# A change to a kernel

A Trainium2 kernel in Tile for eight cores. Each change is traced through the code before it is run; then its result is given, and at the end why.

## The inputs

From the reference program:

~~~python
D_MODEL = 2048
BATCH = 1
SEQ = 256
DEPTH = 2
N_MIXERS = 2
N_ATTN = (DEPTH + 1) // 2
N_HGRN = DEPTH // 2
ATTN_HEAD_DIM = 64
ATTN_HEADS = D_MODEL // ATTN_HEAD_DIM
ATTN_KV_HEADS = ATTN_HEADS // 8
ATTN_GROUP = ATTN_HEADS // ATTN_KV_HEADS
WINDOW = 128
BLOCK = 128
ATTN_Q_DIM = ATTN_HEADS * ATTN_HEAD_DIM
ATTN_KV_DIM = ATTN_KV_HEADS * ATTN_HEAD_DIM
ATTN_IN_DIM = ATTN_Q_DIM + 2 * ATTN_KV_DIM
ATTN_SCALE = 1.0 / math.sqrt(ATTN_HEAD_DIM)
HGRN_EXPAND = 128
HGRN_HEADS = D_MODEL // HGRN_EXPAND
HGRN_DK = HGRN_EXPAND
HGRN_DV = D_MODEL // HGRN_HEADS
HGRN_FDIM = HGRN_HEADS * HGRN_DK
HGRN_IDIM = HGRN_HEADS * HGRN_DV
HGRN_IN_DIM = 2 * HGRN_FDIM + 2 * HGRN_IDIM
HGRN_SCALE = 1.0 / math.sqrt(HGRN_DK)
CHUNK = 64
D_FF = 4 * D_MODEL
N_MOD = 6
EPS = 1e-6
kernel_name = "hybrid_swa_hgrn2_block"
_first_inputs = setup_float32
_narrow_inputs = setup_float32
~~~

The reference program's inputs, by name, type and shape, before any split over the cores:

~~~text
x: bfloat16 [1, 256, 2048]
c: bfloat16 [1, 2048]
mod_w: bfloat16 [2, 2048, 12288]
mod_b: bfloat16 [2, 12288]
norm_mix: bfloat16 [2, 2048]
norm_mlp: bfloat16 [2, 2048]
attn_w_in: bfloat16 [1, 2048, 2560]
attn_w_out: bfloat16 [1, 2048, 2048]
attn_q_gain: bfloat16 [1, 64]
attn_k_gain: bfloat16 [1, 64]
attn_sinks: bfloat16 [1, 32]
hgrn_w_in: bfloat16 [1, 2048, 8192]
hgrn_w_out: bfloat16 [1, 2048, 2048]
hgrn_o_gain: bfloat16 [1, 16, 128]
hgrn_lb_logits: bfloat16 [2, 2048]
mlp_w1: bfloat16 [2, 2048, 8192]
mlp_w2: bfloat16 [2, 8192, 2048]
~~~

## The kernel

This version passes the check below. Parts that the changes do not touch are left out, as marked.

~~~python
import numpy as np
import ml_dtypes
import concourse.bass as bass
import concourse.tile as tile
from concourse import mybir
CORES = ("core_a", "core_b", "hbm")
F32 = mybir.dt.float32
BF = mybir.dt.bfloat16
AF = mybir.ActivationFunctionType
OP = mybir.AluOpType
AX = mybir.AxisListType
RING = 12
DEPTH = 4
GROUPS = [list(range(8))]
# ... lines 15 to 28 left out
def _const_tables():
    p = np.arange(128)[:, None]
    f = np.arange(128)[None, :]
    ident = (p == f).astype(np.float32)
    bd64 = ((p // 64) == (f // 64)).astype(np.float32) / 64.0
    dup = ((f % 64) == p).astype(np.float32)
    c128 = np.full((128, 128), 1.0 / 128.0, np.float32)
    cmask = (np.arange(64)[None, :] >= (p % 64)).astype(np.float32)
    same = np.where(f <= p, f - p, NEG).astype(np.float32)
    prev = np.where(f > p, f - p - 128, NEG).astype(np.float32)
    cb = np.concatenate([ident, bd64, dup, c128, np.ones((128, 128), np.float32)], axis=1)
    cf = np.concatenate([ident, same, prev, same, cmask], axis=1)
# ... lines 41 to 43 left out
def kernel(tc, ins, outs):
# ... lines 45 to 51 left out
    MS = mybir.EngineType
    with (
        tc.sbuf_pool(name="const", bufs=1) as C,
        tc.sbuf_pool(name="wts", bufs=RING) as W,
        tc.sbuf_pool(name="xch", bufs=1) as X,
        tc.sbuf_pool(name="work", bufs=2) as P,
        tc.psum_pool(name="mm", bufs=4) as PM,
        tc.psum_pool(name="aux", bufs=3) as PA,
        tc.psum_pool(name="small", bufs=1) as PS,
        tc.manual_schedule(engines={MS.PE, MS.SP}),
    ):
        pid = sp.partition_id()
        pid_a = act.partition_id()
        xf = X.tile([128, 2, 2048], BF, name="xf", tag="Y")
        xsrc = ins["x"][0].rearrange("(t p) c -> p t c", p=128)
        stream = []
        gate = []
        def wload(out, in_):
            d = sp.dma_start(out=out, in_=in_)
            while gate:
                tc.add_manual_dep(d.ins, gate.pop().ins.name, sync_dep, reason="exchange first")
            if len(stream) >= DEPTH:
                tc.add_manual_dep(d.ins, stream[-DEPTH].ins.name, sync_dep, reason="stream depth")
            stream.append(d)
# ... lines 76 to 86 stand in the diff
            act.dma_start(out=rows[j * 12:(j + 1) * 12, :], in_=mb[:, bass.ds(pid_a * 256 + j * 128, 128)])
        act.dma_start(out=rows[24:28, :], in_=ins["norm_mix"][:, :].rearrange("l (j p) -> (l j) p", p=128))
        act.dma_start(out=rows[28:32, :], in_=ins["norm_mlp"][:, :].rearrange("l (j p) -> (l j) p", p=128))
        x_tok = C.tile([128, 2, 256], BF, name="x_tok")
        act.dma_start(out=x_tok[:], in_=xsrc[:, :, bass.ds(pid_a * 256, 256)])
        slope = C.tile([128, 4], F32, name="slope")
        act.dma_start(out=slope[:], in_=sl_d[bass.ds(pid_a, 1), :].partition_broadcast(128))
        rows2 = C.tile([8, 128], BF, name="rows2")
        for i, nm in enumerate(("attn_q_gain", "attn_k_gain")):
            for hh in range(2):
                pool.dma_start(out=rows2[i:i + 1, hh * 64:(hh + 1) * 64], in_=ins[nm][:, :])
        pool.dma_start(out=rows2[2:4, :], in_=ins["hgrn_o_gain"][0])
        pool.dma_start(out=rows2[4:8, :], in_=ins["hgrn_lb_logits"][:, :].rearrange("l (j p) -> (l j) p", p=128))
        cf = C.tile([128, 576], F32, name="cf")
        pool.dma_start(out=cf[:], in_=cf_d[:, :])
        ident_f, negd, cmask = cf[:, 0:128], cf[:, 128:512], cf[:, 512:576]
        sink_b = C.tile([128, 4], BF, name="sink_b")
        pool.dma_start(out=sink_b[:], in_=ins["attn_sinks"][:, :].partition_broadcast(128))
        live = {}
        def kp(src):
            return src.rearrange("(k p) n -> p k n", p=128)
        def load(nm):
            t = W.tile([128, 4096], BF, name="w", tag="w")
            kind = nm[0]
            if kind == "kv":
# ... lines 112 to 115 left out
                        wload(v[:, k0:k0 + 8, i * 64:(i + 1) * 64], src[:, k0:k0 + 8, :])
                live[nm] = v
                return
            if kind == "w2":
                v = t[:].rearrange("p (m n) -> p m n", m=8)
                src = ins["mlp_w2"][nm[1], :, nm[2] * 512:(nm[2] + 1) * 512].rearrange("(m p) n -> p m n", p=128)
                n = 2
            else:
                v = t[:].rearrange("p (k n) -> p k n", k=16)
                n = 4
                if kind == "mod":
                    src = ins["mod_w"][nm[1], :, bass.ds(pid * 256 + nm[2] * 2048, 256)].rearrange("(p j) n -> p j n", j=16)
                elif kind == "q":
                    src = kp(ins["attn_w_in"][0, :, bass.ds(pid * 256, 256)])
                elif kind == "wo":
                    src = kp(ins["attn_w_out" if nm[1] == 0 else "hgrn_w_out"][0])
                elif kind == "w1":
                    src = kp(ins["mlp_w1"][nm[1], :, nm[2] * 256:(nm[2] + 1) * 256])
                elif kind == "h":
                    src = kp(ins["hgrn_w_in"][0, :, bass.ds(pid * 256 + nm[1] * 2048, 256)])
# ... lines 136 to 142 stand in the diff
        order += [("w1", 1, i) for i in range(4)] + [("mod", 1, 5)] + [("w2", 1, i) for i in range(4)]
        pending = list(order)
        def feed(n, after=None):
            if after is not None:
# ... lines 147 to 154 stand in the diff
        act.activation(e[:], c_sb[:], AF.Exp, scale=-1.0)
        dve.tensor_scalar(e[:], e[:], 1.0, None, OP.add)
        dve.reciprocal(e[:], e[:])
# ... lines 158 to 166 stand in the diff
            mw = live.pop(("mod", l, g))
            ps = PS.tile([128, 2], F32, name="gv", tag="gv")
            for nt in range(2):
                for j in range(16):
                    pe.matmul(ps[:, nt:nt + 1], mw[:, j, nt * 128:(nt + 1) * 128], cond[:, j:j + 1], start=(j == 0), stop=(j == 15))
            dve.tensor_tensor(modv[l][:, g, :], ps[:], mbv[:, l * 6 + g, :], OP.add)
        def gain_for(l, sc_g, nrow):
            a = P.tile([128, 2], F32, name="again", tag="again")
            dve.scalar_tensor_tensor(a[:], modv[l][:, sc_g, :], 1.0, prm[:, nrow:nrow + 2], OP.add, OP.mult)
            return a
        def rstd_from(ss):
            act.activation(ss[:], ss[:], AF.Ln, scale=1.0 / 2048.0, bias=eps[:])
            act.activation(ss[:], ss[:], AF.Exp, scale=-0.5)
            dg = P.tile([128, 2, 128], F32, name="dg", tag="dg")
            for t in range(2):
                dve.tensor_scalar(dg[:, t, :], ident_f, ss[:, t:t + 1], None, OP.mult)
            ps = PA.tile([128, 256], F32, name="rps", tag="aux")
            pe.matmul(ps[:], ones_f[:], dg[:].rearrange("p a b -> p (a b)"), start=True, stop=True)
            r = P.tile([128, 256], F32, name="rstd", tag="rstd")
            act.copy(r[:], ps[:])
            return r
        def make_rstd(SS):
            ss = P.tile([128, 2], F32, name="ss", tag="ss")
            dve.tensor_reduce(ss[:], SS[:].rearrange("p r (j t) -> p t r j", j=2), AX.XY, OP.add)
# ... lines 191 to 196 stand in the diff
        ssq = P.tile([128, 4], F32, name="ssq", tag="ssq")
        for t in range(2):
            for q in range(2):
                tb = PM.tile([128, 8, 128], BF, name="tb", tag="mm")
                for i in range(8):
# ... lines 202 to 207 stand in the diff
            tpx = PA.tile([128, 2, 128], BF, name="tpx", tag="aux")
            for j in range(2):
                pe.transpose(tpx[:, j, :], x_tok[:, t, j * 128:(j + 1) * 128], ident)
            act.copy(xT[:, :, t * 128:(t + 1) * 128], tpx[:])
        U = X.tile([128, 2, 8, 258], BF, name="U", tag="U")
        AG0 = C.tile([128, 8, 2], F32, name="AG0")
        SH0 = C.tile([128, 8, 2], BF, name="SH0")
        with tc.collective(replica_groups=GROUPS, shared_outs=[AG0[:], SH0[:]], sems=2) as cc:
# ... lines 216 to 237 stand in the diff
        qkg = C.tile([128, 1], F32, name="qkg")
        dve.tensor_scalar(qkg[:], prm[:, 32:33], prm[:, 33:34], 0.125, OP.mult, OP.mult)
        ogain = prm[:, 34:36]
        sink = C.tile([128, 4], F32, name="sink")
        dve.tensor_copy(sink[:], sink_b[:])
        bias = C.tile([128, 4, 384], F32, name="bias")
        sbs = C.tile([128, 4, 386], F32, name="sbs")
        for h in range(4):
            for col in (128, 385):
                dve.tensor_copy(sbs[:, h, col:col + 1], sink[:, h:h + 1])
            dve.tensor_scalar(bias[:, h, :], negd, slope[:, h:h + 1], None, OP.mult)
        rstd = rstd_from(ss0)
        lbm = C.tile([128, 2], F32, name="lbm")
        dve.tensor_tensor(lbm[:], prm[:, 36:38], prm[:, 38:40], OP.max)
        lb2 = C.tile([128, 2, 2], F32, name="lb2")
        for l in range(2):
            dve.tensor_tensor(lb2[:, l, :], prm[:, 36 + 2 * l:38 + 2 * l], lbm[:], OP.subtract)
        act.activation(lb2[:], lb2[:], AF.Exp)
        lbs = C.tile([128, 2], F32, name="lbs")
        dve.tensor_tensor(lbs[:], lb2[:, 0, :], lb2[:, 1, :], OP.add)
        dve.reciprocal(lbs[:], lbs[:])
        lb = C.tile([128, 2], F32, name="lb")
# ... lines 260 to 265 stand in the diff
        am = C.tile([128, 4, 128], BF, name="am")
        dve.memset(am[:], 0.0)
        def proj(U, views, mid=None):
            pss = [PM.tile([128, 512], F32, name="mmps", tag="mm") for _ in views]
            out = None
            for j in range(2):
                for ps, w in zip(pss, views):
                    for R in range(8):
                        pe.matmul(ps[:, 0:257], w[:, R * 2 + j, :], U[:, j, R, 0:257], start=(j == 0 and R == 0), stop=(j == 1 and R == 7))
            if mid is not None:
                out = mid()
            return (pss, out) if mid is not None else pss
        def lin(ps, rstd, out, op1=None, s1=None):
            t = P.tile([128, 256], F32, name="lt", tag="lt")
            dve.tensor_tensor(t[:], ps[:, 0:256], rstd[:], OP.mult)
            if op1 is None:
# ... lines 282 to 289 stand in the diff
            sq = P.tile([128, 256], BF, name="sqh", tag=sqtag)
            act.activation(sq[:], src, AF.Square)
            ms = PA.tile([128, 256], F32, name="ms", tag="aux")
            pe.matmul(ms[:], avg, sq[:], start=True, stop=True)
            rq = P.tile([128, 256], F32, name="rq", tag="rq")
            act.activation(rq[:], ms[:], AF.Ln, bias=eps[:])
            act.activation(rq[:], rq[:], AF.Exp, scale=-0.5)
            return rq
        class Send:
            def __init__(self, cc, sems, U, SS, l, sh_g, a, gate, xT, nfeed):
                self.nfeed = nfeed
                self.cc, self.sems, self.U, self.SS, self.a, self.xT = cc, sems, U, SS, a, xT
                self.gate = gate
                self.ga = P.tile([128, 2], F32, name="ga", tag="ga")
                dve.tensor_tensor(self.ga[:], a[:], gate, OP.mult)
                self.xa = P.tile([128, 2, 256], F32, name="xa", tag="xa", bufs=1)
                self.pay = []
                for j in range(2):
                    act.activation(self.xa[:, j, :], xT[:, j, :], AF.Copy, scale=a[:, j:j + 1])
                    pay = P.tile([128, 258], BF, name="pay", tag="pay")
                    dve.tensor_copy(pay[:, 256:258], modv[l][:, sh_g, j:j + 1].to_broadcast([128, 2]))
                    self.pay.append(pay)
                self.ssp = PA.tile([128, 2, 2], F32, name="ssp", tag="aux")
                self.xn = P.tile([128, 2, 256], F32, name="xT", tag="xT")
                self.inc = []
                self.sq = []
            def piece(self, j, ps):
                pay = self.pay[j]
                dve.scalar_tensor_tensor(pay[:, 0:256], ps[:, 0:256], self.ga[:, j:j + 1], self.xa[:, j, :], OP.mult, OP.add)
                self.inc.append(self.cc.remote_dma_broadcast_einops(self.U[:, j], pay[:], remote_sem=self.sems[j], repeat="R p f -> S p R f"))
                dve.scalar_tensor_tensor(self.xn[:, j, :], ps[:, 0:256], self.gate[:, j:j + 1], self.xT[:, j, :], OP.mult, OP.add)
                sq = P.tile([128, 256], BF, name="sq", tag="sq")
                act.activation(sq[:], self.xn[:, j, :], AF.Square)
                self.sq.append(sq)
            def sums(self, j):
                for t in range(2):
                    pe.matmul(self.ssp[:, j, t:t + 1], self.sq[j][:, t * 128:(t + 1) * 128], ones_b[:, 0:1], start=True, stop=True)
            def finish(self):
                ssb = P.tile([128, 2, 2], F32, name="ssb", tag="ssb")
                dve.tensor_copy(ssb[:], self.ssp[:])
                inc = self.cc.remote_dma_broadcast_einops(self.SS[:], ssb[:].rearrange("p a b -> p (a b)"), remote_sem=self.sems[2], repeat="R p f -> S p R f")
                feed(self.nfeed, self.cc.last_trigger)
                for j in range(2):
                    self.cc.wait_inc(self.sems[j], self.inc[j], acquire=[self.U[:, j]])
                self.cc.wait_inc(self.sems[2], inc, acquire=[self.SS[:]])
                return self.xn
        def new_U():
            U = X.tile([128, 2, 8, 258], BF, name="U", tag="U")
            SS = X.tile([128, 8, 4], F32, name="SS", tag="SS", bufs=2)
            return U, SS
        def out_proj_send(cc, O, l, xT, nrow, U, SS, nfeed):
            w = take(("wo", l))
            snd = Send(cc, cc.sems[2:5], U, SS, l, 3, gain_for(l, 4, nrow), modv[l][:, 2, :], xT, nfeed)
            pss = [PM.tile([128, 512], F32, name="mmps", tag="mm") for _ in range(2)]
            for j in range(2):
                for jt in range(2):
                    for R in range(8):
                        pe.matmul(pss[jt][:, 0:256], w[:, R * 2 + j, jt * 128:(jt + 1) * 128], O[:, j, R, :], start=(j == 0 and R == 0), stop=(j == 1 and R == 7))
# ... lines 348 to 354 stand in the diff
            rstd = None
            for i in range(4):
                v = split128(take(("w1", l, i)))
                if i == 0:
                    pss, rstd = proj(U, v, lambda: make_rstd(SS))
                else:
                    pss = proj(U, v)
                for h, ps in enumerate(pss):
                    t = P.tile([128, 256], F32, name="mt", tag="mt")
                    lin(ps, rstd, t[:], OP.max, 0.0)
                    act.activation(a[:, 2 * i + h, :], t[:], AF.Square)
            return a
        O = X.tile([128, 2, 8, 256], BF, name="O", tag="O")
        Un, SS = None, None
        qn = C.tile([128, 2, 256], BF, name="qn")
# ... lines 370 to 389 stand in the diff
        kps = PA.tile([128, 256], F32, name="kps", tag="aux")
        pe.matmul(kps[:], dup[0:64, :], kv[0:64, :], start=True, stop=True)
        act.copy(kd[:], kps[:])
        dve.scalar_tensor_tensor(qn[:, 0, :], ts[1][:], qkg[:], rqs[0 + 1][:], OP.mult, OP.mult)
        rq = inv_norm(ts[2][:], bd64, "sq")
        dve.scalar_tensor_tensor(qn[:, 1, :], ts[2][:], qkg[:], rq[:], OP.mult, OP.mult)
        vps = PA.tile([128, 2, 64], BF, name="vps", tag="aux")
        for tt in range(2):
            pe.transpose(vps[:, tt, :], kv[64:128, tt * 128:(tt + 1) * 128], ident[64:128, 64:128])
        dve.tensor_copy(vt[:], vps[:])
        Un, SS = new_U()
        with tc.collective(replica_groups=GROUPS, shared_outs=[O[:], Un[:], SS[:]], sems=5) as cc:
            S = []
            for h in range(4):
                b0 = (h % 2) * 64
                sps = PM.tile([128, 384], F32, name="sps", tag="mm")
                pe.matmul(sps[:, 0:128], qn[b0:b0 + 64, h // 2, 0:128], kd[b0:b0 + 64, 0:128], start=True, stop=True)
                pe.matmul(sps[:, 128:384], qn[b0:b0 + 64, h // 2, 128:256], kd[b0:b0 + 64, 0:256], start=True, stop=True)
                S.append(sps)
            gemv(0, 2)
            segs = ((0, 128, 0), (128, 384, 129))
            probs = []
            for h in range(4):
# ... lines 413 to 417 left out
                for i, (lo, hi, c0) in enumerate(segs):
                    dve.tensor_tensor_reduce(sb[:, c0:c0 + hi - lo], S[h][:, lo:hi], bias[:, h, lo:hi], 1.0, sink[:, h:h + 1], OP.add, OP.max, mx[:, i:i + 1])
                dve.tensor_scalar(nm[:], mx[:], -1.0, None, OP.mult)
                for i, (lo, hi, c0) in enumerate(segs):
                    act.activation(pb[:, c0:c0 + hi - lo + 1], sb[:, c0:c0 + hi - lo + 1], AF.Exp, bias=nm[:, i:i + 1], accum_out=sm[:, i:i + 1])
                dve.reciprocal(sm[:], sm[:])
                for i, (lo, hi, c0) in enumerate(segs):
                    dve.tensor_scalar(pb[:, c0:c0 + hi - lo], pb[:, c0:c0 + hi - lo], sm[:, i:i + 1], None, OP.mult)
                probs.append(pb)
            incs = []
            ops = PM.tile([128, 2, 256], F32, name="ops", tag="mm")
            pt_sb = {}
            def flip(h):
                pt = PA.tile([128, 384], BF, name="pt", tag="aux")
                for i in range(3):
                    c0 = i * 128 + (i > 0)
                    pe.transpose(pt[:, i * 128:(i + 1) * 128], probs[h][:, c0:c0 + 128], ident)
                pts = P.tile([128, 384], BF, name="pts", tag="pts")
                (act.copy if h % 2 else dve.tensor_copy)(pts[:], pt[:])
                pt_sb[h] = pts
            def values(h):
                j, b0 = h // 2, (h % 2) * 64
                pts = pt_sb[h]
                pe.matmul(ops[b0:b0 + 64, j, 0:128], vt[:, 0, :], pts[:, 0:128], start=True, stop=True)
                pe.matmul(ops[b0:b0 + 64, j, 128:256], vt[:, 0, :], pts[:, 128:256], start=True, stop=False)
                pe.matmul(ops[b0:b0 + 64, j, 128:256], vt[:, 1, :], pts[:, 256:384], start=False, stop=True)
                if h % 2:
# ... lines 445 to 464 stand in the diff
        hid = mlp_hidden(U, SS, 0)
        Z = X.tile([128, 2, 8, 256], BF, name="Z", tag="O")
        Y = X.tile([128, 2, 8, 256], BF, name="Y", tag="Y")
        Un, SS = new_U()
# ... lines 469 to 476 stand in the diff
                            pe.matmul(ps[:, s * 256:(s + 1) * 256], w2[q][:, m, s * 256 + j * 128:s * 256 + (j + 1) * 128], hid[:, m, :], start=(m == 0), stop=(m == 7))
                    dst = Y[:, j, 2 * q:2 * q + 2, :].rearrange("p a b -> p (a b)")
                    if q % 2:
                        act.copy(dst, ps[:])
                    else:
                        dve.tensor_copy(dst, ps[:])
                incs.append(cc.remote_dma_broadcast_einops(Z[:, j], Y[:, j], remote_sem=cc.sems[j], rearrange="R p S f -> S p R f"))
            feed(1, cc.last_trigger)
            gemv(0, 5)
# ... lines 486 to 511 stand in the diff
            ps = PA.tile([128, 2, 2, 128], BF, name="trp", tag="aux")
            for tt in range(2):
# ... lines 514 to 558 stand in the diff
                for i in range(2):
# ... lines 560 to 598 stand in the diff
                    for c in (2 * tt, 2 * tt + 1):
# ... lines 600 to 615 stand in the diff
        U = Un
        hid = mlp_hidden(U, SS, 1)
        gemv(1, 5)
        dg = P.tile([128, 2, 128], F32, name="dg", tag="dg")
        for j in range(2):
            dve.tensor_scalar(dg[:, j, :], ident_f, modv[1][:, 5, j:j + 1], None, OP.mult)
        gps = PA.tile([128, 256], F32, name="rps", tag="aux")
        xtk = P.tile([128, 2, 256], F32, name="xtk", tag="xa", bufs=1)
        xpss = []
        for t in range(2):
            xps = PA.tile([128, 2, 128], F32, name="xps", tag="aux")
            for j in range(2):
                pe.transpose(xps[:, j, :], xT[:, j, t * 128:(t + 1) * 128], ident_f)
            act.copy(xtk[:, t, :], xps[:].rearrange("p a b -> p (a b)"))
        Z = X.tile([128, 2, 2, 8, 128], BF, name="Z", tag="O")
        Y = X.tile([128, 2, 2, 8, 128], BF, name="Y", tag="Y")
        Fo = X.tile([128, 2, 2, 8, 128], BF, name="Fo", tag="U")
        g2 = P.tile([128, 256], F32, name="g2", tag="rstd")
        out = outs[0][0].rearrange("(t p) (r s c) -> t s p r c", p=128, r=8, s=2)
        with tc.collective(replica_groups=GROUPS, shared_outs=[Z[:], Fo[:]], sems=8) as cc:
            w2 = [take(("w2", 1, q)) for q in range(4)]
            incs = {}
            def block(t, s, qs):
                ps = PM.tile([128, 512], F32, name="mmps", tag="mm")
                for i, q in enumerate(qs):
                    for m in range(8):
                        pe.matmul(ps[:, i * 256:(i + 1) * 256], hid[:, m, t * 128:(t + 1) * 128], w2[q][:, m, :].rearrange("p (r s c) -> p r s c", r=2, s=2)[:, :, s, :], start=(m == 0), stop=(m == 7))
                dst = Y[:, t, s, 2 * qs[0]:2 * qs[0] + 4, :].rearrange("p a b -> p (a b)")
                (dve.tensor_copy if qs[0] else act.copy)(dst, ps[:])
            def scatter(i, t, s):
                incs[i] = cc.remote_dma_broadcast_einops(Z[:, t, s], Y[:, t, s], remote_sem=cc.sems[i], rearrange="R p S f -> S p R f")
            def gather(i, t, s):
                cc.wait_inc(cc.sems[i], incs[i], acquire=[Z[:, t, s]])
                ps = fold(Z[:, t, s])
                xo = P.tile([128, 128], F32, name="xo", tag="xo")
                dve.tensor_tensor(xo[:], ps[:, 0:128], g2[:, s * 128:(s + 1) * 128], OP.mult)
                xb = P.tile([128, 128], BF, name="xb", tag="xb")
                dve.tensor_tensor(xb[:], xo[:], xtk[:, t, s * 128:(s + 1) * 128], OP.add)
                inc = cc.remote_dma_broadcast_einops(Fo[:, t, s], xb[:], remote_sem=cc.sems[4 + i], repeat="R p f -> S p R f")
                cc.wait_inc(cc.sems[4 + i], inc, acquire=[Fo[:, t, s]])
                act.dma_start(out=out[t, s], in_=Fo[:, t, s])
            pieces = [(0, 0), (0, 1), (1, 0), (1, 1)]
            for i, (t, s) in enumerate(pieces):
                block(t, s, (0, 1))
                if i == 0:
                    pe.matmul(gps[:], ones_f[:], dg[:].rearrange("p a b -> p (a b)"), start=True, stop=True)
                    act.copy(g2[:], gps[:])
# ... lines 663 to 668 left out
~~~

## The check

Each version is built for the chip and then run in the instruction-level simulator with its race detector on. The run must end, and the outputs must be finite and agree with the reference within bounds. A version can fail by a data race, a semaphore race, a deadlock, NaN or inf, wrong values, a read of memory that it has not written, or a refusal by the build. The simulator fills memory that was never written with NaN and refuses most reads of bytes that still belong to an earlier tile. Tile gives a tile its slot at its first write; tiles of one tag take their slots in the order in which the code first writes them, while other ready work may be reordered; a deadlock over slots is found when the kernel is built.

## Change 1, to the kernel above

~~~diff
--- before.py
+++ after.py
@@ -76,11 +76,18 @@
         for t in range(2):
             for q in range(2):
                 wload(xf[:, t, q * 1024:(q + 1) * 1024], xsrc[:, t, q * 1024:(q + 1) * 1024])
+        wm = C.tile([128, 512], BF, name="wm")
+        dve.memset(wm[:], 0.0)
+        def warm(n):
+            ps = PS.tile([128, 512], F32, name="warm", tag="gv")
+            for _ in range(n):
+                pe.matmul(ps[:], wm[:, 0:128], wm[:], start=True, stop=True)
         c_sb = C.tile([128, 16], BF, name="c_sb")
         act.dma_start(out=c_sb[:], in_=ins["c"][:, :].rearrange("o (p j) -> p (o j)", p=128))
         cb = C.tile([128, 640], BF, name="cb")
         act.dma_start(out=cb[:], in_=cb_d[:, :])
         ident, bd64, dup, c128, ones_b = (cb[:, i * 128:(i + 1) * 128] for i in range(5))
+        act.preload_act_table_set("natural_log_exp_and_others")
         rows = C.tile([32, 128], BF, name="rows")
         mb = ins["mod_b"][:, :].rearrange("l (g c) -> (l g) c", g=6)
         for j in range(2):
@@ -136,7 +143,7 @@
             for i in range(4):
                 wload(v[:, n * i:n * i + n, :], src[:, n * i:n * i + n, :])
             live[nm] = v
-        order = [("mod", 0, 1), ("kv",), ("mod", 0, 0), ("q",), ("mod", 0, 2), ("wo", 0), ("mod", 0, 4), ("mod", 0, 3)]
+        order = [("mod", 0, 1), ("kv",), ("q",), ("mod", 0, 0), ("mod", 0, 2), ("wo", 0), ("mod", 0, 4), ("mod", 0, 3)]
         order += [("w1", 0, i) for i in range(4)] + [("w2", 0, i) for i in range(4)]
         order += [("mod", 0, 5), ("mod", 1, 1), ("mod", 1, 0)]
         order += [("h", 1), ("h", 2), ("h", 0), ("h", 3), ("mod", 1, 2), ("wo", 1), ("mod", 1, 4), ("mod", 1, 3)]
@@ -147,8 +154,7 @@
                 gate.append(after)
             for _ in range(n):
                 load(pending.pop(0))
-        feed(8)
-        act.preload_act_table_set("natural_log_exp_and_others")
+        feed(4)
         eps = C.tile([128, 1], F32, name="eps")
         dve.memset(eps[:], EPS)
         e = C.tile([128, 16], F32, name="c_e")
@@ -158,9 +164,7 @@
         cond = C.tile([128, 16], BF, name="cond")
         dve.tensor_tensor(cond[:], e[:], c_sb[:], OP.mult)
         prm = C.tile([128, 40], F32, name="prm")
-        tp = PA.tile([128, 32], BF, name="tp", tag="aux")
-        pe.transpose(tp[:], rows[:], ident[0:32, 0:32])
-        dve.tensor_copy(prm[:, 0:32], tp[:])
+        warm(6)
         mbv = prm[:, 0:24].rearrange("p (j lg) -> p lg j", j=2)
         modv = [C.tile([128, 6, 2], F32, name=f"modv{l}") for l in range(2)]
         def gemv(l, g):
@@ -191,6 +195,8 @@
             return rstd_from(ss)
         ones_f = C.tile([128, 128], F32, name="ones_f")
         dve.memset(ones_f[:], 1.0)
+        def split128(v):
+            return [v[:, :, i * 128:(i + 1) * 128] for i in range(v.shape[2] // 128)]
         xr = X.tile([128, 16, 256], BF, name="xr", tag="O")
         junk = P.tile([128, 2048], BF, name="junk", tag="hid", bufs=1)
         ss0 = P.tile([128, 2], F32, name="ss", tag="ss")
@@ -202,6 +208,9 @@
                     pe.transpose(tb[:, i, :], xf[:, t, (q * 8 + i) * 128:(q * 8 + i + 1) * 128], ident)
                 dve.tensor_copy(xr[:, q * 8:(q + 1) * 8, t * 128:(t + 1) * 128], tb[:])
                 act.activation(junk[:, q * 1024:(q + 1) * 1024], xf[:, t, q * 1024:(q + 1) * 1024], AF.Square, accum_out=ssq[:, 2 * t + q:2 * t + q + 1])
+        tp = PA.tile([128, 32], BF, name="tp", tag="aux")
+        pe.transpose(tp[:], rows[:], ident[0:32, 0:32])
+        dve.tensor_copy(prm[:, 0:32], tp[:])
         dve.tensor_tensor(ss0[:], ssq[:].rearrange("p (t q) -> p t q", q=2)[:, :, 0], ssq[:].rearrange("p (t q) -> p t q", q=2)[:, :, 1], OP.add)
         xT = P.tile([128, 2, 256], F32, name="xT", tag="xT")
         for t in range(2):
@@ -216,22 +225,28 @@
             gemv(0, 1)
             a0 = gain_for(0, 1, 24)
             inc = cc.remote_dma_broadcast_einops(AG0[:], a0[:], remote_sem=cc.sems[0], repeat="R p f -> S p R f")
-            kv_ps = PM.tile([128, 512], F32, name="mmps", tag="mm")
             wkv = live.pop(("kv",))
+            qw = split128(live.pop(("q",)))
             cc.wait_inc(cc.sems[0], inc, acquire=[AG0[:]])
+            warm(6)
             for R in range(8):
                 for j in range(2):
                     dve.tensor_scalar(U[:, j, R, 0:256], xr[:, R * 2 + j, :], AG0[:, R, j:j + 1], None, OP.mult)
-            for k in range(16):
-                pe.matmul(kv_ps[:, 0:256], wkv[:, k, :], U[:, k % 2, k // 2, 0:256], start=(k == 0), stop=(k == 15))
+            p_ps = []
+            for w in [wkv] + qw:
+                ps = PM.tile([128, 512], F32, name="mmps", tag="mm")
+                for k in range(16):
+                    pe.matmul(ps[:, 0:256], w[:, k, :], U[:, k % 2, k // 2, 0:256], start=(k == 0), stop=(k == 15))
+                p_ps.append(ps)
             gemv(0, 0)
             sh0 = C.tile([128, 2], BF, name="sh0")
             dve.tensor_copy(sh0[:], modv[0][:, 0, :])
             inc1 = cc.remote_dma_broadcast_einops(SH0[:], sh0[:], remote_sem=cc.sems[1], repeat="R p f -> S p R f")
+            feed(4, cc.last_trigger)
             cc.wait_inc(cc.sems[1], inc1, acquire=[SH0[:]])
-        def bias_col(ps, w):
+        def bias_col(col, w):
             for k in range(16):
-                pe.matmul(ps[:, 256:257], w[:, k, :], SH0[:, k // 2, k % 2:k % 2 + 1], start=(k == 0), stop=(k == 15))
+                pe.matmul(b_ps[:, col:col + 1], w[:, k, :], SH0[:, k // 2, k % 2:k % 2 + 1], start=(k == 0), stop=(k == 15))
         tp2 = PA.tile([128, 8], BF, name="tp2", tag="aux")
         pe.transpose(tp2[:], rows2[:], ident[0:8, 0:8])
         dve.tensor_copy(prm[:, 32:40], tp2[:])
@@ -260,6 +275,9 @@
         dve.tensor_tensor(lb[:], lb2[:, 1, :], lbs[:], OP.mult)
         oml = C.tile([128, 2], F32, name="oml")
         dve.tensor_scalar(oml[:], lb[:], -1.0, 1.0, OP.mult, OP.add)
+        lnoml = C.tile([128, 2], F32, name="lnoml")
+        dve.tensor_scalar(lnoml[:], oml[:], 1e-37, None, OP.max)
+        act.activation(lnoml[:], lnoml[:], AF.Ln)
         rst = C.tile([128, 512], BF, name="rst")
         dve.memset(rst[:], 1.0)
         dve.memset(rst[:].rearrange("p (a b) -> p a b", b=64)[:, :, 0:1], 0.0)
@@ -282,8 +300,6 @@
                 dve.tensor_scalar(out, t[:], ps[:, 256:257], None, OP.add)
             else:
                 dve.tensor_scalar(out, t[:], ps[:, 256:257], s1, OP.add, op1)
-        def split128(v):
-            return [v[:, :, i * 128:(i + 1) * 128] for i in range(v.shape[2] // 128)]
         def take(nm):
             return live.pop(nm)
         def inv_norm(src, avg, sqtag):
@@ -348,7 +364,9 @@
                     if j == 1:
                         snd.piece(jt, pss[jt])
             for j in range(2):
+                warm(2)
                 snd.sums(j)
+            warm(3)
             return snd.finish()
         def mlp_hidden(U, SS, l):
             a = P.tile([128, 8, 256], BF, name="hid", tag="hid", bufs=1)
@@ -370,20 +388,17 @@
         kv = C.tile([128, 256], BF, name="kv")
         kd = C.tile([128, 256], BF, name="kd")
         vt = C.tile([128, 2, 64], BF, name="vt")
-        qw = split128(take(("q",)))
-        q_ps = [PM.tile([128, 512], F32, name="mmps", tag="mm") for _ in range(2)]
-        for half in range(2):
-            for ps, w in zip(q_ps, qw):
-                for k in range(half * 8, half * 8 + 8):
-                    pe.matmul(ps[:, 0:256], w[:, k, :], U[:, k % 2, k // 2, 0:256], start=(k == 0), stop=(k == 15))
-        bias_col(kv_ps, wkv)
-        for ps, w in zip(q_ps, qw):
-            bias_col(ps, w)
+        warm(4)
+        b_ps = PA.tile([128, 3], F32, name="b_ps", tag="aux")
+        for i, w in enumerate([wkv] + qw):
+            bias_col(i, w)
         ts = []
-        for ps in [kv_ps] + q_ps:
+        for i, ps in enumerate(p_ps):
             t = P.tile([128, 256], F32, name="qt", tag="qt", bufs=3)
-            lin(ps, rstd, t[:])
+            dve.tensor_tensor(t[:], ps[:, 0:256], rstd[:], OP.mult)
             ts.append(t)
+        for i in range(3):
+            dve.tensor_scalar(ts[i][:], ts[i][:], b_ps[:, i:i + 1], None, OP.add)
         rqs = [inv_norm(ts[0][:], bd64, "sq"), inv_norm(ts[1][:], bd64, "sq")]
         dve.tensor_tensor(kv[0:64, :], ts[0][0:64, :], rqs[0][0:64, :], OP.mult)
         dve.tensor_copy(kv[64:128, :], ts[0][64:128, :])
@@ -445,20 +460,24 @@
                     oT = P.tile([128, 256], BF, name="oT", tag="oT")
                     dve.tensor_copy(oT[:], ops[:, j, :])
                     incs.append(cc.remote_dma_broadcast_einops(O[:, j], oT[:], remote_sem=cc.sems[j], repeat="R p f -> S p R f"))
+            warm(2)
+            gemv(0, 4)
+            warm(2)
             flip(0)
             for h in range(4):
                 if h < 3:
                     flip(h + 1)
+                warm(2)
                 values(h)
+            gemv(0, 3)
+            warm(4)
             feed(2, cc.last_trigger)
-            gemv(0, 4)
-            gemv(0, 3)
             for j in range(2):
                 cc.wait_inc(cc.sems[j], incs[j], acquire=[O[:, j]])
             xT = out_proj_send(cc, O, 0, xT, 28, Un, SS, 10)
         U = Un
         def fold(src):
-            ps = PM.tile([128, 512], F32, name="mmps", tag="mm")
+            ps = PA.tile([128, 256], F32, name="fps", tag="aux")
             for R in range(8):
                 pe.matmul(ps[:, 0:src.shape[2]], ident, src[:, R, :], start=(R == 0), stop=(R == 7))
             return ps
@@ -469,8 +488,12 @@
         with tc.collective(replica_groups=GROUPS, shared_outs=[Z[:], Un[:], SS[:]], sems=5) as cc:
             w2 = [take(("w2", 0, q)) for q in range(4)]
             incs = []
+            folds = []
             for j in range(2):
                 for q in range(4):
+                    if j == 1 and q == 3:
+                        cc.wait_inc(cc.sems[0], incs[0], acquire=[Z[:, 0]])
+                        folds.append(fold(Z[:, 0]))
                     ps = PM.tile([128, 512], F32, name="mmps", tag="mm")
                     for s in range(2):
                         for m in range(8):
@@ -486,26 +509,28 @@
             gemv(1, 1)
             gemv(1, 0)
             snd = Send(cc, cc.sems[2:5], Un, SS, 1, 0, gain_for(1, 1, 26), modv[0][:, 5, :], xT, 7)
+            snd.piece(0, folds[0])
+            cc.wait_inc(cc.sems[1], incs[1], acquire=[Z[:, 1]])
+            snd.piece(1, fold(Z[:, 1]))
             for j in range(2):
-                cc.wait_inc(cc.sems[j], incs[j], acquire=[Z[:, j]])
-                snd.piece(j, fold(Z[:, j]))
-            for j in range(2):
+                warm(2)
                 snd.sums(j)
+            warm(3)
             xT = snd.finish()
         U = Un
         O = X.tile([128, 2, 8, 256], BF, name="O", tag="O")
         def hw(nm, dt):
             return P.tile([128, 512], dt, name=nm, tag=nm, bufs=1)
-        zf, zq, zg, bc, d1, t1, t2 = (hw(n, F32) for n in ("zf", "zq", "zg", "hb", "hd", "ht1", "ht2"))
+        zf, zq, zg, bc, d1, t1, t2, lf = (hw(n, F32) for n in ("zf", "zq", "zg", "hb", "hd", "ht1", "ht2", "hlf"))
         ke, kl, qe, qb, sg, eb, ed = (hw(n, BF) for n in ("ke", "kl", "qe", "qb", "sg", "eb", "ed"))
         vT = P.tile([128, 2, 256], BF, name="vT", tag="vT", bufs=1)
         dec = P.tile([128, 8], F32, name="dec", tag="dec", bufs=1)
         vtok = P.tile([128, 2, 2, 128], BF, name="vtok", tag="vtok", bufs=1)
         kltok = P.tile([128, 2, 2, 128], BF, name="kltok", tag="kltok", bufs=1)
-        def ch(t):
-            return t[:].rearrange("p (n s) -> p n s", s=64)
-        def last(t, i):
-            return ch(t)[:, :, i:i + 1].to_broadcast([128, 8, 64])
+        def ch(t, h):
+            return t[:, hs(h)].rearrange("p (n s) -> p n s", s=64)
+        def last(t, h, i):
+            return ch(t, h)[:, :, i:i + 1].to_broadcast([128, 4, 64])
         def hs(h):
             return slice(h * 256, (h + 1) * 256)
         def tr(dst, src):
@@ -514,45 +539,76 @@
                 for h in range(2):
                     pe.transpose(ps[:, tt, h, :], src[:, h, tt * 128:(tt + 1) * 128], ident)
             act.copy(dst[:], ps[:])
-        pss, rstd = proj(U, split128(take(("h", 1))), lambda: make_rstd(SS))
-        for h in range(2):
-            lin(pss[h], rstd, zf[:, hs(h)], OP.max, -43.0)
-        act.activation(t1[:], zf[:], AF.Exp, scale=-1.0)
-        for h in range(2):
+        def forget(h):
+            act.activation(t1[:, hs(h)], zf[:, hs(h)], AF.Exp, scale=-1.0)
             act.activation(t2[:, hs(h)], t1[:, hs(h)], AF.Ln, scale=lb[:, h:h + 1], bias=1.0)
-        act.activation(t1[:], t1[:], AF.Ln, bias=1.0)
-        dve.tensor_tensor(t2[:], t2[:], t1[:], OP.subtract)
-        dve.tensor_tensor_scan(bc[:], rst[:], t2[:], 0.0, OP.mult, OP.add)
-        dve.tensor_tensor(zf[:], zf[:], t1[:], OP.add)
-        dve.tensor_tensor(zf[:], zf[:], bc[:], OP.add)
-        act.activation(dec[:], ch(bc)[:, :, 63], AF.Exp)
-        dve.tensor_tensor(ch(t1), last(bc, 63), ch(zf), OP.subtract)
-        dve.tensor_tensor(ch(t2), last(bc, 31), ch(zf), OP.subtract)
-        act.activation(kl[:], t1[:], AF.Exp)
-        act.activation(ke[:], t2[:], AF.Exp)
-        dve.tensor_tensor(ch(d1), ch(bc), last(bc, 31), OP.subtract)
-        act.activation(ed[:], d1[:], AF.Exp)
-        act.activation(eb[:], bc[:], AF.Exp)
-        for h in range(2):
-            for t in (kl, ke):
-                dve.tensor_scalar(t[:, hs(h)], t[:, hs(h)], oml[:, h:h + 1], None, OP.mult)
-        def sigmoid(z, s, t):
+            act.activation(t1[:, hs(h)], t1[:, hs(h)], AF.Ln, bias=1.0)
+        def decay(h):
+            dve.tensor_tensor(lf[:, hs(h)], t2[:, hs(h)], t1[:, hs(h)], OP.subtract)
+            dve.scalar_tensor_tensor(zf[:, hs(h)], zf[:, hs(h)], lnoml[:, h:h + 1], t1[:, hs(h)], OP.subtract, OP.add)
+            dve.tensor_tensor_scan(bc[:, hs(h)], rst[:, hs(h)], lf[:, hs(h)], 0.0, OP.mult, OP.add)
+            act.activation(dec[:, h * 4:h * 4 + 4], ch(bc, h)[:, :, 63], AF.Exp)
+            act.activation(eb[:, hs(h)], bc[:, hs(h)], AF.Exp)
+        def keys(h):
+            dve.tensor_tensor(zf[:, hs(h)], zf[:, hs(h)], bc[:, hs(h)], OP.add)
+            dve.tensor_tensor(ch(t2, h), last(bc, h, 31), ch(zf, h), OP.subtract)
+            act.activation(ke[:, hs(h)], t2[:, hs(h)], AF.Exp)
+            dve.tensor_tensor(ch(t1, h), last(bc, h, 63), ch(zf, h), OP.subtract)
+            act.activation(kl[:, hs(h)], t1[:, hs(h)], AF.Exp)
+            dve.tensor_tensor(ch(d1, h), ch(bc, h), last(bc, h, 31), OP.subtract)
+            act.activation(ed[:, hs(h)], d1[:, hs(h)], AF.Exp)
+        def sigmoid(z, o, t):
             act.activation(t, z, AF.Exp, scale=-1.0)
             act.activation(t, t, AF.Ln, bias=1.0)
-            act.activation(s, t, AF.Exp, scale=-1.0)
-        pss = proj(U, split128(take(("h", 2))))
-        for h in range(2):
-            lin(pss[h], rstd, vT[:, h, :])
-        pss = proj(U, split128(take(("h", 0))))
-        for h in range(2):
-            lin(pss[h], rstd, zq[:, hs(h)], OP.max, -43.0)
-        sigmoid(zq[:], sg[:], d1[:])
-        dve.scalar_tensor_tensor(sg[:], zq[:], 128.0 ** -0.5, sg[:], OP.mult, OP.mult)
-        dve.tensor_tensor(qe[:], sg[:], ed[:], OP.mult)
-        dve.tensor_tensor(qb[:], sg[:], eb[:], OP.mult)
-        tr(vtok, vT[:])
-        tr(kltok, kl[:].rearrange("p (h t) -> p h t", h=2))
-        def mid():
+            act.activation(o, t, AF.Exp, scale=-1.0)
+        def queries(h):
+            dve.scalar_tensor_tensor(sg[:, hs(h)], zq[:, hs(h)], 128.0 ** -0.5, sg[:, hs(h)], OP.mult, OP.mult)
+            dve.tensor_tensor(qe[:, hs(h)], sg[:, hs(h)], ed[:, hs(h)], OP.mult)
+            dve.tensor_tensor(qb[:, hs(h)], sg[:, hs(h)], eb[:, hs(h)], OP.mult)
+        aps = {}
+        def scores(h):
+            a = PA.tile([128, 2, 64], F32, name="aps", tag="aux")
+            for c in range(4):
+                b0 = (c % 2) * 64
+                o0 = h * 256 + c * 64
+                pe.matmul(a[b0:b0 + 64, c // 2, 32:64], ke[:, o0:o0 + 64], qe[:, o0 + 32:o0 + 64], start=True, stop=True)
+                pe.matmul(a[b0:b0 + 32, c // 2, 0:32], ke[:, o0:o0 + 32], qe[:, o0:o0 + 32], start=True, stop=True)
+            aps[h] = a
+        def mask(h):
+            for b0 in (0, 64):
+                for lo, n in ((32, 64), (0, 32)):
+                    dve.tensor_tensor(am[b0:b0 + n, 2 * h:2 * h + 2, b0 + lo:b0 + lo + 32], aps[h][b0:b0 + n, :, lo:lo + 32], cmask[b0:b0 + n, lo:lo + 32].unsqueeze(1).to_broadcast([n, 2, 32]), OP.mult)
+        Un, SS2 = new_U()
+        with (
+            tc.collective(replica_groups=GROUPS, shared_outs=[O[:], Un[:], SS2[:]], sems=5) as cc,
+            tc.manual_schedule(engines={MS.DVE, MS.Activation}),
+        ):
+            ps_f, rstd = proj(U, split128(take(("h", 1))), lambda: make_rstd(SS))
+            ps_v = proj(U, split128(take(("h", 2))))
+            for h in range(2):
+                lin(ps_f[h], rstd, zf[:, hs(h)], OP.max, -43.0)
+                forget(h)
+            decay(0)
+            lin(ps_v[0], rstd, vT[:, 0, :])
+            decay(1)
+            lin(ps_v[1], rstd, vT[:, 1, :])
+            ps_q = proj(U, split128(take(("h", 0))))
+            keys(0)
+            lin(ps_q[0], rstd, zq[:, hs(0)], OP.max, -43.0)
+            sigmoid(zq[:, hs(0)], sg[:, hs(0)], lf[:, hs(0)])
+            keys(1)
+            lin(ps_q[1], rstd, zq[:, hs(1)], OP.max, -43.0)
+            sigmoid(zq[:, hs(1)], sg[:, hs(1)], lf[:, hs(1)])
+            queries(0)
+            wg = split128(take(("h", 3)))
+            ps_g = proj(U, wg[0:1])
+            tr(vtok, vT[:])
+            tr(kltok, kl[:].rearrange("p (h t) -> p h t", h=2))
+            queries(1)
+            lin(ps_g[0], rstd, zg[:, hs(0)], OP.max, -43.0)
+            ps_g += proj(U, wg[1:2])
+            scores(0)
+            mask(0)
             upe = PA.tile([128, 2, 2, 128], F32, name="upe", tag="aux")
             upo = PA.tile([128, 2, 128], F32, name="upo", tag="aux")
             for h in range(2):
@@ -560,39 +616,19 @@
                     pe.matmul(upe[:, h, i, :], kltok[0:64, i, h, :], vtok[0:64, i, h, :], start=True, stop=True)
             for h in range(2):
                 pe.matmul(upo[:, h, :], kltok[64:128, 0, h, :], vtok[64:128, 0, h, :], start=True, stop=True)
-            return upe, upo
-        pss, (upe, upo) = proj(U, split128(take(("h", 3))), mid)
-        sgs = []
-        for h in range(2):
-            lin(pss[h], rstd, zg[:, hs(h)], OP.max, -43.0)
-            gs = P.tile([128, 256], F32, name="gs", tag="gs")
-            sigmoid(zg[:, hs(h)], gs[:], d1[:, hs(h)])
-            dve.tensor_tensor(gs[:], zg[:, hs(h)], gs[:], OP.mult)
-            sgs.append(gs)
-        Un, SS = new_U()
-        with tc.collective(replica_groups=GROUPS, shared_outs=[O[:], Un[:], SS[:]], sems=5) as cc:
-            aps = PA.tile([128, 4, 64], F32, name="aps", tag="aux")
-            for h in range(2):
-                for c in range(4):
-                    b0 = (c % 2) * 64
-                    o0 = h * 256 + c * 64
-                    pe.matmul(aps[b0:b0 + 64, h * 2 + c // 2, 32:64], ke[:, o0:o0 + 64], qe[:, o0 + 32:o0 + 64], start=True, stop=True)
-                    pe.matmul(aps[b0:b0 + 32, h * 2 + c // 2, 0:32], ke[:, o0:o0 + 32], qe[:, o0:o0 + 32], start=True, stop=True)
-            for b0 in (0, 64):
-                for lo, n in ((32, 64), (0, 32)):
-                    dve.tensor_tensor(am[b0:b0 + n, :, b0 + lo:b0 + lo + 32], aps[b0:b0 + n, :, lo:lo + 32], cmask[b0:b0 + n, lo:lo + 32].unsqueeze(1).to_broadcast([n, 4, 32]), OP.mult)
+            sgs = [P.tile([128, 256], F32, name="gs", tag="gs") for _ in range(2)]
+            sigmoid(zg[:, hs(0)], sgs[0][:], d1[:, hs(0)])
             sbf = P.tile([128, 2, 3, 128], BF, name="sbf", tag="sbf", bufs=1)
-            for h in range(2):
+            def states(h):
                 st = P.tile([128, 2, 128], F32, name="st", tag="st")
                 act.copy(sbf[:, h, 0, :], upe[:, h, 0, :])
                 dve.tensor_copy(st[:, 0, :], upe[:, h, 0, :])
                 dve.scalar_tensor_tensor(st[:, 1, :], st[:, 0, :], dec[:, h * 4 + 1:h * 4 + 2], upo[:, h, :], OP.mult, OP.add)
+                dve.tensor_copy(sbf[:, h, 1, :], st[:, 1, :])
                 dve.scalar_tensor_tensor(sbf[:, h, 2, :], st[:, 1, :], dec[:, h * 4 + 2:h * 4 + 3], upe[:, h, 1, :], OP.mult, OP.add)
-                act.copy(sbf[:, h, 1, :], st[:, 1, :])
-            gemv(1, 2)
+            opss = []
             incs = []
-            opss = []
-            for h in range(2):
+            def mix(h):
                 ops = PM.tile([128, 512], F32, name="mmps", tag="mm")
                 for tt in range(2):
                     pe.matmul(ops[:, tt * 128:(tt + 1) * 128], vtok[:, tt, h, :], am[:, h * 2 + tt, :], start=True, stop=False)
@@ -600,16 +636,32 @@
                         if c:
                             pe.matmul(ops[:, c * 64:(c + 1) * 64], sbf[:, h, c - 1, :], qb[:, h * 256 + c * 64:h * 256 + (c + 1) * 64], start=False, stop=(c % 2 == 1))
                 opss.append(ops)
-            for h in range(2):
-                ops = opss[h]
-                rq = inv_norm(ops[:, 0:256], c128, "sq")
+            def emit(h, rq):
                 dve.tensor_tensor(rq[:], rq[:], sgs[h][:], OP.mult)
                 oT = P.tile([128, 256], BF, name="oT", tag="oT")
-                dve.scalar_tensor_tensor(oT[:], ops[:, 0:256], ogain[:, h:h + 1], rq[:], OP.mult, OP.mult)
+                dve.scalar_tensor_tensor(oT[:], opss[h][:, 0:256], ogain[:, h:h + 1], rq[:], OP.mult, OP.mult)
                 incs.append(cc.remote_dma_broadcast_einops(O[:, h], oT[:], remote_sem=cc.sems[h], repeat="R p f -> S p R f"))
+            states(0)
+            scores(1)
+            lin(ps_g[1], rstd, zg[:, hs(1)], OP.max, -43.0)
+            mask(1)
+            states(1)
+            warm(2)
+            mix(0)
+            sigmoid(zg[:, hs(1)], sgs[1][:], d1[:, hs(1)])
+            dve.tensor_tensor(sgs[0][:], zg[:, hs(0)], sgs[0][:], OP.mult)
+            gemv(1, 2)
+            rq0 = inv_norm(opss[0][:, 0:256], c128, "sq")
+            mix(1)
+            rq1 = inv_norm(opss[1][:, 0:256], c128, "sq")
+            dve.tensor_tensor(sgs[1][:], zg[:, hs(1)], sgs[1][:], OP.mult)
+            emit(0, rq0)
+            emit(1, rq1)
+            SS = SS2
             feed(2, cc.last_trigger)
             gemv(1, 4)
             gemv(1, 3)
+            warm(2)
             for h in range(2):
                 cc.wait_inc(cc.sems[h], incs[h], acquire=[O[:, h]])
             xT = out_proj_send(cc, O, 1, xT, 30, Un, SS, 6)
~~~

### Trace

1. Hunks in order.
 - `wm`, `warm`: a 1024 B tile in `C`, and a `[128,512]` F32 tile (one bank) under `gv` in `PS`. The table preload moves up.
 - `order` swaps `q` and `mod 0 0`; `feed(8)` becomes `feed(4)` plus a later `feed(4, cc.last_trigger)`.
 - `tp` moves after the `tb` loop; `split128` moves up.
 - Three projections run inside the first collective; the biases go to `b_ps` (`aux`).
 - `lnoml` is new; `warm` calls are scattered.
 - gemv(0,4) and gemv(0,3) move; `fold` moves to `aux`, and the first fold is pulled into the j=1 loop.
 - HGRN is halved per `h`, gains `lf`, runs DVE and Activation in manual order, and opens its collective before the projections.

2. `warm`. `dve.memset(wm[:], 0.0)` precedes every matmul that reads it. 512 fp32 columns are 2048 B, exactly one bank, and the output is F32. The banks are 4 `mm`, 3 `aux`, 1 `gv`, 8 in all. Its result is never read, so its slot falls free when its own matmuls end. The next `gemv` may then start, and a `warm` after a `gemv` waits for that gemv's DVE add. That add does not depend on the later `warm`, so no cycle forms.

3. Weights. The first four loads are mod01, kv, q, mod00. The first collective pops mod01, kv, q and mod00, all present. The second four are mod02, wo0, mod04, mod03, needed from the attention collective on. Does the gated SP queue block its own trigger? The trigger for `inc1` needs gemv(0,0), whose mod00 lies in the first four. Later counts are 8, 10, 20, 21, 28, 30 and 36, as before. Loads 21–27 reuse slots of loads no later than 15, which are the first MLP's and are consumed before HGRN. h1, h2, h0, h3 are loads 19–22, fed before HGRN begins.

4. `tp` moved. `prm[:, 0:32]` is still written before gemv(0,1), its first reader through `mbv`. `ident` comes from `cb`, loaded earlier.

5. Projections. `p_ps` takes three of four `mm` slots; the four `tb` tiles before it end with their copies. `b_ps[:, col]` is three groups in one bank. Each start clears bits over the bank, as the Trainium skill's PSUM page states, but the earlier column has already stopped and its data stays. The PSUM scalar `b_ps[:, i:i+1]` is fp32 `[P,1]`. The `aux` order rps, b_ps, ms, ms, kps, ms, vps never needs four at once. The four `sps` tiles come after `p_ps` is read by `tensor_tensor`.

6. Early fold. At j=1, q=3, `incs[0]` was appended at the end of j=0. Every core sends j=0 before it waits on `sems[0]`, so no core waits on a send placed behind its own wait. `folds[0]` holds one `aux` slot until `piece(0, folds[0])`; the second fold takes another, and `ssp` is first written in `sums`. Three suffice. In the last collective `src.shape[2]` is 128 and the columns 0:128 are read: within the `[128,256]` tile.

7. HGRN algebra. `zf` becomes zf − lnoml + t1, then + bc; exp(last − zf) thus carries the factor exp(lnoml) = oml that the removed multiply applied. The scan runs per 256 columns, and `rst` is zero at 0 and 256, so halving changes nothing. `dec[:, h*4:h*4+4]` gets four chunk ends per half. `lf` is the scan input in `decay(h)` and scratch for `sigmoid` only later. `eb` is written in `decay`, `ed` in `keys`, both before `queries(h)`. `kltok` follows `keys(1)`.

8. HGRN slots, in program order. `mm`: ps_f 2 and ps_v 2 fill four; ps_q needs ps_f released, and both `lin(ps_f[h])` precede it. ps_g takes ps_v's slots, and `ops` the slots of ps_q. Two `ops` plus two `pss` in `out_proj_send` make four. `aux`: aps[0] ends with `mask(0)`; then upe, upo and aps[1] make three, and `mask(1)` and `states(1)` precede the `ms` tiles. `rq` holds two of two, `gs` two of two. `mask` reads only the written blocks of each aps tile.

9. Collective opened early. `Un, SS2 = new_U()` precedes `proj(U, ...)`, and tag `U` has one slot, so could remote data overwrite the U still read? Un's bytes wait for the release of U, which depends on all its accessors, the fourth `proj` included. Does that release wait in turn on Un? Besides their `mm` slots (step 8), the projections need U, SS and loaded weights. Un's first sends come in `out_proj_send`, after all of them. How the collective announces that its outputs are ready is not printed, and the Trainium skill does not say; no manual PE, DVE or ACT instruction printed before the last `proj` waits for Un. `make_rstd(SS)` still sees the old SS, since the new one is named SS2 and `SS` has two slots.

10. Space. New: wm 1024, lf 2048, lnoml 8 bytes.
 - W: 12×8192 = 98304. X: 8192+8192+8256+256 = 24896.
 - C, by printed tiles: cb 1280, cf 2304, bias 6144, sbs 6176, wm 1024, rst, am, qn and x_tok 4096, kv, kd and vt 1280, ones_f 512, rows pair 512, the small ones 588; 23916.
 - P, by printed tiles: eight F32 halves 16384, seven BF 7168, vT, vtok, kltok, sbf and dec 4640, hid 4096, xT 4096, xa 2048, qt 3072, the seven double 1024 B tags (dg, rstd, lt, mt, rq, gs, st) 14336, pay, sq, pts, oT, xo and xb 6152, small 112; 62104.
 
 That is 209220. The softmax tiles in the left-out lines (four live `pb` of 772 B if 386 BF columns) add about 3136, giving 212356 against 212992 for 208 KiB. Padding of small tiles could use up the 636 bytes. The total cannot be closed, since those lines are not printed and the limit is given only approximately.

11. Weighing. No traced order, slot count or value fails. The riskiest new access is the write of Un in the slot of U, closed by U's release after the fourth `proj`; the next risk is the tight space sum. The forecast is a pass, with the build's refusal for space or a slot cycle at the collective's entry as the main alternatives.

Verdict before the run: it passes the check (chance of passing: 66 in 100).

### Result

The version was refused by the build.

~~~text
ValueError: Not enough space for pool "work" with 64.21875 kb per partition, max_allocated=0 in MemoryType.SB. There was 63.875 kb per partition left
Pool allocated at kernel.py:66
~~~

## Trying a fix

The message asks 64.21875 kb (65760 bytes) per partition for pool "work" and finds 63.875 kb (65408) left: 352 bytes short. Step 10 left this sum open. The change adds `wm`, 512 BF columns or 1024 bytes, in `C`; `lnoml`, 8 bytes before padding, in `C`; and `lf`, 512 F32 columns or 2048 bytes, in `work`. No printed tile gets smaller, so these additions set off the refusal. The repair has to free at least 352 bytes. `wm` holds only zeros, and its length matters only as the moving operand. With 256 columns it takes 512 bytes, and two matmuls of 256 columns stream what one of 512 did, so `warm(n)` keeps its streamed column count. Folding `lf` into `t2` would instead tie the scan input to scratch that the halved HGRN order reuses.

~~~diff
--- before.py
+++ after.py
@@ -77,10 +77,10 @@
             for q in range(2):
                 wload(xf[:, t, q * 1024:(q + 1) * 1024], xsrc[:, t, q * 1024:(q + 1) * 1024])
-        wm = C.tile([128, 512], BF, name="wm")
+        wm = C.tile([128, 256], BF, name="wm")
         dve.memset(wm[:], 0.0)
         def warm(n):
             ps = PS.tile([128, 512], F32, name="warm", tag="gv")
-            for _ in range(n):
-                pe.matmul(ps[:], wm[:, 0:128], wm[:], start=True, stop=True)
+            for _ in range(2 * n):
+                pe.matmul(ps[:, 0:256], wm[:, 0:128], wm[:], start=True, stop=True)
         c_sb = C.tile([128, 16], BF, name="c_sb")
         act.dma_start(out=c_sb[:], in_=ins["c"][:, :].rearrange("o (p j) -> p (o j)", p=128))
~~~

`C` gives back 512 bytes, so "work" finds 65920 for its 65760, with 160 to spare. The `warm` tile is never read, so its unwritten columns do no harm, and each matmul stays in one bank. The refusal may have hidden a later fault: above all the HGRN collective now opens while U is still read, with Un in its slot, under manual DVE and Activation order. The traced slot counts hold, so a pass is likelier. Chance of passing: 77 in 100.

The patched version passed the check.

The run confirms that the shorter `wm` closes the shortfall and shows no second fault; the patched version was not run on a chip. The patch cures the fault: zero columns are streamed in equal number, by twice as many matmuls, and no part of the change is given up. "No printed tile gets smaller" holds for SBUF only: in PSUM, `aps` shrinks from `[128, 4, 64]` to `[128, 2, 64]`, and the tile of `fold` shrinks too.

## Why change 1 failed

The rule is that the last SBUF pool, "work", must fit in what the earlier pools leave. Each tag takes its largest tile, rounded up to 32 B per partition, times its buffers. The change adds 2048 B to it, and 1056 B to pool "const" with `lnoml` padded to 32 B.

By arithmetic, not run, neither share is too big alone: without `lf` the pool would need 63712 B, and without `wm` and `lnoml` 66464 B would be left. Before the change both were absent, which left 2752 B spare.

On a chip. The build refuses this version, so no program exists and nothing reaches a chip.

The trace in hindsight. Step 10 reached the right place and stopped short. It added raw sizes to 212356 B against 212992 B, noted that "Padding of small tiles could use up the 636 bytes", and did not add the padding, although SBUF tiles are padded to 32 B per partition.

In `work`, the five small double tags grow by 208 B, `pay` (516 to 544, twice) by 56, four `pb` (772 to 800) by 112, and `mx`, `nm`, `sm` by 144. That is 520 B, and 65240 + 520 = 65760, exactly the message's figure, under the trace's own guess at the unprinted softmax tiles. In `const`, the printed small tiles grow by 308 B, of which `lnoml` is 24. The sum 213184 already passes 208 KiB by 192 B; the other 160 B are not explained by printed lines.

Step 11 then counted an open sum as a mere alternative. The risk it ranked first, Un in the slot of U, did not show when the patched version ran. Steps 9 and 11 also miscount: HGRN now makes five `proj` calls, since `wg` is split over two, so the last reader of U is the fifth, `ps_g += proj(U, wg[1:2])`; the argument about U's release holds with that call in its place.

To carry over. When a change adds tiles to SBUF pools that are nearly full, round the largest tile of each tag up to 32 B per partition and multiply by the tag's buffers before summing, and add the growth of all pools together: a tile in an earlier pool reduces what the last pool may take.
